# A change to a kernel

A Trainium2 kernel in Tile. Each change is traced through the code before it is run; then its result is given, and at the end why.

## The inputs

From the reference program:

~~~python
D_MODEL = 1024
BATCH = 1
SEQ = 2048
DEPTH = 1
DEC_BATCH = 8
DEC_SEQ = 1
PAST_LEN = 1024
PAGE_SIZE = 128
HEAD_DIM = 128
HEADS_PER_GROUP = 4
GROUPS = ((128, 1), (512, 4), (2048, 16))
N_GROUPS = len(GROUPS)
N_HEADS = N_GROUPS * HEADS_PER_GROUP
ATTN_QKV = N_HEADS * HEAD_DIM
ATTN_OUT = HEADS_PER_GROUP * HEAD_DIM
CONV_CH = D_MODEL // 2
CONV_WIDTH = 31
ALPHA = (2.0 * DEPTH) ** 0.25
BETA = (8.0 * DEPTH) ** -0.25
LN_EPS = 1e-5
NEG = -1e30
IN_SIZES = (ATTN_QKV, ATTN_QKV, ATTN_QKV, ATTN_OUT, 2 * CONV_CH, CONV_CH, D_MODEL, D_MODEL)
IN_COLS = sum(IN_SIZES)
SPLIT_POINTS = tuple(int(s) for s in np.cumsum(IN_SIZES)[:-1])
kernel_name = "hybrid_dilated_swa_conformer_conv_decode_step"
_first_inputs = setup_inputs
_narrow_inputs = setup_inputs
~~~

The reference program's inputs, by name, type and shape:

~~~text
x_prompt: float32 [1, 2048, 1024]
x_sample: float32 [8, 1, 1024]
c_prompt: float32 [1, 1024]
c_sample: float32 [8, 1024]
cache_kv_w128: float32 [8, 128, 2, 4, 128]
cache_kv_w512: float32 [8, 512, 2, 4, 128]
cache_kv_w2048: float32 [8, 1024, 2, 4, 128]
state_conv: float32 [8, 30, 512]
w_c: float32 [1024, 3072]
b_c: float32 [3072]
w_in: float32 [1024, 8704]
b_in: float32 [8704]
conv_w: float32 [31, 512]
conv_b: float32 [512]
conv_norm_g: float32 [512]
conv_norm_b: float32 [512]
w_pa: float32 [512, 1024]
w_pb: float32 [512, 1024]
w_o: float32 [1024, 1024]
ln_g: float32 [1024]
ln_b: float32 [1024]
~~~

## The kernel

This version passes the check below. Parts that the changes do not touch are left out, as marked.

~~~python
import math
from contextlib import ExitStack
import concourse.bass as bass
import concourse.tile as tile
from concourse import mybir
from concourse._compat import with_exitstack
F32 = mybir.dt.float32
F32R = mybir.dt.float32r
AF = mybir.ActivationFunctionType
OP = mybir.AluOpType
AX = mybir.AxisListType
PSUM = bass.MemoryType.PSUM
DRAM = bass.MemoryType.DRAM
P = 128
D = 1024
L = 2048
NB = 8
T = L + NB
KT = D // P
GROUPS = ((128, 1), (512, 4), (2048, 16))
NKEY = (128, 128, 64)
ALPHA = 2.0 ** 0.25
EPS = 1e-5
QSC = 128.0 ** -0.5
BIG = 1e30
UNITS = ((0, 0, 512), (1, 0, 512), (2, 0, 512), (3, 0, 256), (3, 256, 264))
C_Q, C_K, C_V, C_GA, C_UA, C_UG, C_GB, C_MA, C_MB = 0, 12, 24, 36, 40, 44, 48, 52, 60
K_ID, K_TB, K_SB, K_OH, K_END = 0, 128, 384, 707, 771
def slope(g, j):
    return 2.0 ** (-8.0 * (4 * g + j + 1) / 12.0)
def f32(ap):
    return ap.bitcast(F32)
@with_exitstack
def hybrid_layer(ctx: ExitStack, tc: tile.TileContext, I, O):
    nc = tc.nc
    ctx.enter_context(tc.manual_schedule())
    PE, ACT, DVE, POOL = nc.tensor, nc.scalar, nc.vector, nc.gpsimd
    def ld(out, in_):
        nc.sync.dma_start(out, in_)
    clock = {"pe": 0.0, "dve": 0.0}
    def cost(ap, per=1.17, fix=60):
        n = 1
        for s in ap.shape[1:]:
            n *= s
        clock["dve"] += (fix + per * n) / 1000.0
    def vts(out, a, s1, s2, op0, op1=None):
        cost(out, 0.8)
        if op1 is None:
            DVE.tensor_scalar(out, a, s1, None, op0=op0)
        else:
            DVE.tensor_scalar(out, a, s1, s2, op0=op0, op1=op1)
    def vtt(out, a, b, op):
        cost(out)
        DVE.tensor_tensor(out, a, b, op=op)
    def vstt(out, a, s, b, op0, op1):
        cost(out)
        DVE.scalar_tensor_tensor(out, a, s, b, op0=op0, op1=op1)
    def vred(out, a, op, negate=False):
        cost(a)
        DVE.tensor_reduce(out, a, axis=AX.X, op=op, negate=negate)
    def vcopy(out, a):
        cost(out, 1.0)
        DVE.tensor_copy(out, a)
    post = []
    def later(fn):
        post.append(fn)
    def flush():
        fns, post[:] = post[:], []
        for fn in fns:
            fn()
    cst = ctx.enter_context(tc.tile_pool(name="cst", bufs=1))
    hp = ctx.enter_context(tc.tile_pool(name="hp", bufs=1))
    dp = ctx.enter_context(tc.tile_pool(name="dp", bufs=1, space=DRAM))
    wa = ctx.enter_context(tc.tile_pool(name="wa", bufs=2))
    psA_cm = tc.tile_pool(name="psA", bufs=1, space=PSUM)
    psA = psA_cm.__enter__()
    def ps(tag, shape=(P, 512)):
        bufs = {"pm": 3, "S": 2, "PT": 2, "U": 1}[tag]
        return psA.tile(list(shape), F32, name="ps_" + tag, tag=tag, bufs=bufs)
    kc = cst.tile([P, K_SB], F32, name="kc")
    ld(kc, I["consts"][:, :K_SB])
    ident = kc[:, K_ID:K_ID + P]
    tab = kc[:, K_TB:K_TB + 256]
    mhalf = cst.tile([P, 1], F32, name="mhalf")
    DVE.memset(mhalf, -0.5)
    orow = [dp.tile([L, 3, 130], F32, name=f"orow{j}") for j in range(4)]
    og_d = dp.tile([4, P, T], F32, name="og_d")
    cg_d = dp.tile([4, P, T], F32, name="cg_d")
    tm_d = dp.tile([8, P, T], F32, name="tm_d")
    tn_d = dp.tile([8, P, T], F32, name="tn_d")
    smp_d = dp.tile([3, 3, 32, P], F32, name="smp_d")
    gate_d = dp.tile([9, D], F32, name="gate_d")
    def h_tiles(x):
        return [hp.tile([P, KT, 512 if c < 3 else 520], F32R, name=f"h{c}{x}", tag=f"h{c}{x}") for c in range(4)]
    raws, wts = {}, {}
    def w_load(col):
        r = wa.tile([P, 1056], F32, name="raw", tag="raw")[:, :D].rearrange("p (k n) -> p k n", n=P)
        ld(r, I["w_in"][:, col * P:(col + 1) * P].rearrange("(k p) n -> p k n", p=P))
        raws[col] = r
    def w_split(col):
        r = raws.pop(col)
        wH = wa.tile([P, KT, P], F32R, name="wH", tag="wH")
        wL = wa.tile([P, 1056], F32R, name="wL", tag="wL")[:, :D].rearrange("p (k n) -> p k n", n=P)
        ACT.activation(wH, r, AF.Copy)
        POOL.tensor_tensor(wL, r, f32(wH), op=OP.subtract)
        wts[col] = (wH, wL)
    seq = [("ma", 0, 0)]
# ... lines 108 to 119 left out
    n_mid = len(seq)
    seq += [("gb", 2, 0), ("gb", 3, 0)]
    def col_of(t):
        kind, a, b = t
        if kind in "qkv":
            return {"q": C_Q, "k": C_K, "v": C_V}[kind] + 4 * a + b
        return {"ga": C_GA, "ua": C_UA, "ug": C_UG, "gb": C_GB, "ma": C_MA, "mb": C_MB}[kind] + a
    st_cm = tc.tile_pool(name="st", bufs=1, side="right")
    st = st_cm.__enter__()
    ctok = st.tile([9, D], F32, name="ctok", tag="ctok")
    nc.scalar.dma_start(ctok[0:1, :], I["c_prompt"])
    nc.scalar.dma_start(ctok[1:9, :], I["c_sample"])
    def big(name):
        return st.tile([P, D], F32, name=name, tag="big", bufs=12)
    order = [(h, k) for h in range(2) for k in range(KT)]
    wcs, xs = {}, {}
    def wc_load(half, kt):
        wcs[half, kt] = big("wc")
        ld(wcs[half, kt], I["w_c"][kt * P:(kt + 1) * P, half * D:(half + 1) * D])
    def x_load(tt):
        xs[tt] = big("xs")
        ld(xs[tt], I["x_prompt"][0, tt * P:(tt + 1) * P, :])
    for hk in order[:12]:
        wc_load(*hk)
    bnat = st.tile([92, P], F32, name="bnat")
    nc.scalar.dma_start(bnat[0:68, :], I["b_in"].rearrange("(n p) -> n p", p=P))
    nc.scalar.dma_start(bnat[68:92, :], I["b_c"].rearrange("(n p) -> n p", p=P))
    cwn = st.tile([34, 512], F32, name="cwn")
    nc.scalar.dma_start(cwn[0:31, :], I["conv_w"])
    for r, nm in enumerate(("conv_b", "conv_norm_g", "conv_norm_b")):
        nc.scalar.dma_start(cwn[31 + r:32 + r, :], I[nm].rearrange("(o n) -> o n", o=1))
    cT = cst.tile([P, KT, 9], F32, name="cT")
    cHL = st.tile([P, KT, 18], F32R, name="cHL")
    pc = ps("PT", (P, KT, 9))
    for kt in range(KT):
# ... lines 155 to 158 left out
    bT = cst.tile([P, 92], F32, name="bT")
# ... lines 160 to 162 left out
    hbT = cst.tile([P, 68], F32, name="hbT")
    DVE.tensor_scalar(hbT, bT[:, 0:68], 0.5, None, op0=OP.mult)
    qbT = cst.tile([P, 12], F32, name="qbT")
    DVE.tensor_scalar(qbT, bT[:, 0:12], QSC, None, op0=OP.mult)
    cwT = cst.tile([P, 4, 34], F32, name="cwT")
    pw = ps("U", (P, 4, 34))
    for i in range(4):
        PE.transpose(pw[:, i, :], cwn[:, i * P:(i + 1) * P], ident[:34, :34])
    DVE.tensor_copy(cwT, pw)
    cgb = cst.tile([P, 4, 2], F32, name="cgb")
    DVE.tensor_scalar(cgb, cwT[:, :, 32:34], 0.5, None, op0=OP.mult)
    cgb4 = cst.tile([P, 4, 2], F32, name="cgb4")
    DVE.tensor_scalar(cgb4, cwT[:, :, 32:34], 0.25, None, op0=OP.mult)
    wcH = hp.tile([P, 4, D], F32R, name="wcH", tag="h3H")
    wcL = hp.tile([P, 4, D], F32R, name="wcL", tag="h3L")
    modT = [cst.tile([P, KT, 9], F32, name=f"modT{h}") for h in range(2)]
    for h in range(2):
        pmod = [ps("S", (18, 512)) for _ in range(2)]
        for kt in range(KT):
            i = h * KT + kt
            w = wcs.pop((h, kt))
            H, Lo = wcH[:, i % 4, :], wcL[:, i % 4, :]
            ACT.activation(H, w, AF.Copy)
            (POOL if i % 3 == 2 else DVE).tensor_tensor(Lo, w, f32(H), op=OP.subtract)
            if i + 12 < len(order):
                wc_load(*order[i + 12])
            if i == 4:
                w_load(col_of(seq[0]))
                for tt in range(4):
                    x_load(tt)
            for n in range(2):
                ns = slice(n * 512, (n + 1) * 512)
                PE.matmul(pmod[n], cHL[:, kt, :], H[:, ns], start=kt == 0, stop=False, skip_group_check=True)
                PE.matmul(pmod[n][0:9], cHL[:, kt, 0:9], Lo[:, ns], start=False, stop=kt == KT - 1, skip_group_check=True)
        mrow = st.tile([18, D], F32, name="mrow", tag="ctok")
        DVE.tensor_copy(mrow[:, 0:512], pmod[0])
        ACT.activation(mrow[:, 512:D], pmod[1], AF.Copy)
        pt = ps("PT", (P, KT, 18))
        for kt in range(KT):
            PE.transpose(pt[:, kt, :], mrow[:, kt * P:(kt + 1) * P], ident[:18, :18])
        bias = bT[:, 68 + KT * h:68 + KT * (h + 1)][:, :, None].to_broadcast([P, KT, 9])
        DVE.scalar_tensor_tensor(modT[h], pt[:, :, 0:9], float(h), bias, op0=OP.add, op1=OP.add)
        DVE.tensor_tensor(modT[h], modT[h], pt[:, :, 9:18], op=OP.add)
    shT, s1T = modT
    for tt in range(4, 12):
        x_load(tt)
    w_split(col_of(seq[0]))
    w_load(col_of(seq[1]))
    hH, hL = h_tiles("H"), h_tiles("L")
    def h_step(c, kt):
        px = ps(("S", "PT")[kt % 2])
        for i in range(4):
            PE.transpose(px[:, i * P:(i + 1) * P], xs[4 * c + i][:, kt * P:(kt + 1) * P], ident)
        H, Lo = hH[c][:, kt, 0:512], hL[c][:, kt, 0:512]
        tmp = st.tile([P, 512], F32, name="htmp", tag="htmp", bufs=3)
        DVE.tensor_scalar(tmp, px, s1T[:, kt, 0:1], shT[:, kt, 0:1], op0=OP.mult, op1=OP.add)
        ACT.activation(H, tmp, AF.Copy)
        (POOL if kt % 2 else DVE).tensor_tensor(Lo, tmp, f32(H), op=OP.subtract)
        if kt == KT - 1:
            for i in range(4):
                xs.pop(4 * c + i)
    def h_samples():
        xsm = st.tile([9, D], F32, name="xsm", tag="ctok")[:NB]
        ld(xsm, I["x_sample"].rearrange("b s d -> b (s d)"))
        px = ps("U", (P, KT, NB))
        for kt in range(KT):
            PE.transpose(px[:, kt, :], xsm[:, kt * P:(kt + 1) * P], ident[:NB, :NB])
        tmp = st.tile([P, KT, NB], F32, name="hs")
        DVE.tensor_tensor(tmp, px, s1T[:, :, 1:9], op=OP.mult)
        DVE.tensor_tensor(tmp, tmp, shT[:, :, 1:9], op=OP.add)
        ACT.activation(hH[3][:, :, 512:520], tmp, AF.Copy)
        DVE.tensor_tensor(hL[3][:, :, 512:520], tmp, f32(hH[3][:, :, 512:520]), op=OP.subtract)
    sqkv = {n: cst.tile([P, 3, 32], F32, name="s" + n) for n in "qkv"}
    sga = cst.tile([P, 4, NB], F32, name="sga")
    us = cst.tile([P, 4, NB], F32, name="us")
    oT = cst.tile([P, 4, NB], F32, name="oT")
    def products(p, col, c, n0, n, kt):
        wH, wL = wts[col]
        for x, (a, b) in enumerate(((wH, hH), (wH, hL), (wL, hH))):
            PE.matmul(p[:, :n], a[:, kt, :], b[c][:, kt, n0:n0 + n], start=kt == 0 and x == 0, stop=kt == KT - 1 and x == 2)
    pend = []
    def settle():
        fns, pend[:] = pend[:], []
        for fn in fns:
            fn()
    def unit(col, c, n0, n, ev, late=False):
        p = ps("pm")
        for kt in range(KT):
            products(p, col, c, n0, n, kt)
        clock["pe"] += 24 * n / 2400.0
        settle()
        if late:
            pend.append(lambda: ev(p, c, n0, n))
        else:
            ev(p, c, n0, n)
    def permuted(dst, g, c, n0, n):
        if g == 0:
            return dst[:, c * 512 + n0:c * 512 + n0 + n]
        if g == 1:
            v = dst.rearrange("p (r c i) -> p r c i", r=4, c=4)
            return v[:, :, c, n0 // 4:(n0 + n) // 4].rearrange("p r i -> p i r")
        v = dst.rearrange("p (r i) -> p r i", r=16)
        t0 = c * 512 + n0
        return v[:, :, t0 // 16:(t0 + n) // 16].rearrange("p r i -> p i r")
    def ev_qkv(kind, g, j, dst):
        idx = 4 * g + j
        col = {"q": C_Q, "k": C_K, "v": C_V}[kind] + idx
        bias = qbT[:, idx:idx + 1] if kind == "q" else bT[:, col:col + 1]
        sc = QSC if kind == "q" else 1.0
        def ev(p, c, n0, n):
            npr = min(n, 512 * (c + 1) - 512 * c - n0)
            src = p[:, :npr]
            if g:
                src = src.rearrange("p (i r) -> p i r", r=4 if g == 1 else 16)
            ACT.activation(permuted(dst, g, c, n0, npr), src, AF.Identity, bias=bias, scale=sc)
            if n > npr:
                ACT.activation(sqkv[kind].rearrange("p g (b j) -> p g b j", j=4)[:, g, :, j], p[:, npr:n], AF.Identity,
                               bias=bias, scale=sc)
        return ev
    def ev_merge(dst_d, d, col, pool, tag="ev", bufs=2):
        def ev(p, c, n0, n):
            e = pool.tile([P, 512], F32, name="ev", tag=tag, bufs=bufs)
            ACT.activation(e[:, :n], p[:, :n], AF.Tanh, bias=hbT[:, col:col + 1], scale=0.5)
            later(lambda: ld(dst_d[d, :, c * 512 + n0:c * 512 + n0 + n], e[:, :n]))
        return ev
    def ev_ga(j, pool, otp):
        col = C_GA + j
        def ev(p, c, n0, n):
            npr = min(n, 512 - n0)
            th = pool.tile([P, 512], F32, name="th", tag="th", bufs=1)
            ACT.activation(th[:, :n], p[:, :n], AF.Tanh, bias=hbT[:, col:col + 1], scale=0.5)
            e = pool.tile([P, 512], F32, name="ev", tag="ev", bufs=2)
            ACT.activation(e[:, :n], p[:, :n], AF.Identity, bias=bT[:, col:col + 1])
            if n > npr:
                vstt(sga[:, j, :], th[:, npr:n], 1.0, e[:, npr:n], OP.add, OP.mult)
            po = otp(c, n0, npr)
            vtt(e[:, :npr], e[:, :npr], po, OP.mult)
            vstt(e[:, :npr], th[:, :npr], 1.0, e[:, :npr], OP.add, OP.mult)
            later(lambda: ld(og_d[j, :, c * 512 + n0:c * 512 + n0 + npr], e[:, :npr]))
        return ev
    def batches(g):
        if g == 0:
            return [[(n, n > 0) for n in range(2 * b, 2 * b + 2)] for b in range(8)]
        if g == 1:
            out = [[(4 * r, False) for r in range(4)]]
            for c in range(1, 4):
                for r in (0, 2):
                    out.append([(4 * r + c, True), (4 * (r + 1) + c, True)])
            return out
        return [[(r, False) for r in range(4 * b, 4 * b + 4)] for b in range(4)]
    def orow_ap(g, j, blks):
        b0, nb = blks[0][0], len(blks)
        if g == 0:
            return orow[j][:].rearrange("(n q) g x -> q n g x", q=P)[:, b0:b0 + nb, g, :]
        if g == 1:
            v = orow[j][:].rearrange("(c q r) g x -> c q r g x", c=4, r=4)
            r0, c0 = b0 // 4, b0 % 4
            return v[c0, :, r0:r0 + nb, g, :]
        return orow[j][:].rearrange("(q r) g x -> q r g x", r=16)[:, b0:b0 + nb, g, :]
    def attention(g, j, hi, Q, K, V):
# ... lines 323 to 325 left out
        def segs(blks):
            o, s = [], 0
            for b, prev in blks:
                o.append((b, prev, s))
                s += 2 if prev else 1
            return o
        def s_qk(i):
            S = ps("S", (P, 4, P))
# ... lines 334 to 338 left out
            X = ra.tile([P, 4, P], F32, name="X", tag="X", bufs=2)
            mz = ra.tile([P, 4, 2], F32, name="mz", tag="mz", bufs=4)
# ... lines 341 to 356 left out
        def s_tr(i):
            X, mz = stt[i]
            ns = sum(2 if p else 1 for _, p in bts[i])
            pt = ps("PT", (P, 4, P))
            for s in range(ns):
                PE.transpose(pt[:, s, :], X[:, s, :], ident)
            clock["pe"] += 0.11 * ns
            Y = ra.tile([P, 4, P], F32, name="Y", tag="Y", bufs=2)
            ACT.activation(Y[:, :ns, :], pt[:, :ns, :], AF.Copy)
            stt[i][0] = Y
        def s_pv(i):
            Y, mz = stt.pop(i)
            nb = len(bts[i])
            U = ps("U", (P, 4, P))
# ... lines 371 to 376 left out
            Uo = ra.tile([P, 4, 130], F32, name="Uo", tag="Uo", bufs=2)
# ... lines 378 to 391 left out
    def kv_out(which, g, j, r0, nr):
        if g == 0:
            return O["kv_w128_prompt"][0, :, which, j, :][:, None, :]
        if g == 1:
            return O["kv_w512_prompt"][0, :, which, j, :].rearrange("(i r) d -> i r d", r=4)[:, r0:r0 + nr, :]
        return O["kv_w2048_prompt"][0, :, which, j, :].rearrange("(i r) d -> i r d", r=16)[:, r0:r0 + nr, :]
    def k_rows(g, j, K):
        grp = {0: [[15]], 1: [[3, 7, 11, 15]], 2: [list(range(4 * i, 4 * i + 4)) for i in range(4)]}[g]
        for i, bl in enumerate(grp):
            pt = ps("PT", (P, 4, P))
            for s, b in enumerate(bl):
                PE.transpose(pt[:, s, :], K[:, b * P:(b + 1) * P], ident)
            Y = ra.tile([P, 4, P], F32, name="Y", tag="Y", bufs=2)
            nb = len(bl)
            vcopy(Y[:, :nb, :], pt[:, :nb, :])
            later(lambda Y=Y, i=i, nb=nb: ld(kv_out(0, g, j, 4 * i if g == 2 else 0, nb), Y[:, :nb, :]))
            yield
    def v_rows(g, j, vT, V):
        for i in range(4):
            pt = ps("PT", (P, 4, P))
            for s in range(4):
                PE.transpose(pt[:, s, :], vT[:, (4 * i + s) * P:(4 * i + s + 1) * P], ident)
            vcopy(V[:, 4 * i:4 * i + 4, :], pt)
            if i % 2:
                if i == 3:
                    bl = {0: slice(15, 16), 1: slice(3, 16, 4), 2: slice(0, 16)}[g]
                    later(lambda: ld(kv_out(1, g, j, 0, {0: 1, 1: 4, 2: 16}[g]), V[:, bl, :]))
                yield
    def combiner(j, bufs, pool):
        ov = orow[j][:].rearrange("(n q) g x -> q n (g x)", q=P)
        part = {}
        def load(c):
            o = bufs[c % 2].rearrange("p (n g x) -> p n g x", n=4, g=3)
            ld(o.rearrange("p n g x -> p n (g x)"), ov[:, 4 * c:4 * c + 4, :])
            part[c] = o
        def work(c):
            o = part[c]
            sm = pool.tile([P, 32], F32, name="cs", tag="cs", bufs=2)
            M, R = sm[:, 0:4], sm[:, 4:8]
            F = sm[:, 8:20].rearrange("p (n g) -> p n g", g=3)
            Z = sm[:, 20:32].rearrange("p (n g) -> p n g", g=3)
# ... lines 433 to 445 left out
        def out(c, n0, npr):
            po = ps("S")
            for i in range(npr // P):
                PE.transpose(po[:, i * P:(i + 1) * P], part[c][:, n0 // P + i, 0, 0:P], ident)
            clock["pe"] += 0.44
            return po[:, :npr]
        return load, work, out
    lane = []
    done = set()
    def mark(gen, *names):
        yield from gen
        done.update(names)
    def step_lane():
        while lane:
            try:
                next(lane[0])
                return True
            except StopIteration:
                lane.pop(0)
        return False
    def guard(name):
        while name not in done:
            flush()
            assert step_lane() or name in done, name
    conv_lane = []
    def ga_tile(i, j, bufs, pool, ticks):
        load, work, out = combiner(j, bufs, pool)
        ev = ev_ga(j, pool, out)
        load(0)
        load(1)
        for k, (c, n0, n) in enumerate(UNITS):
# ... lines 477 to 486 left out
    def conv_step():
        while conv_lane:
            try:
                next(conv_lane[0])
                return True
            except StopIteration:
                conv_lane.pop(0)
        if ("conv", 3) in done and "tail" not in done:
            done.add("tail")
            lane.append(mark(conv_samples(), "csamp"))
            lane.append(conv_norm())
        return False
    def tick():
        flush()
        step_lane()
        if "csamp" in done:
            step_lane()
        clock["dve"] = max(clock["dve"], clock["pe"] - 8)
        while clock["dve"] < clock["pe"]:
            if not conv_step():
                break
    def prefetch(i, k):
        if k == 1 and i + 1 < len(seq):
            w_split(col_of(seq[i + 1]))
            if i + 2 < len(seq):
                w_load(col_of(seq[i + 2]))
    col = col_of(seq[0])
    ev = ev_merge(tm_d, 0, col, st, "htmp", 3)
    steps = [(c, kt) for c in range(4) for kt in range(KT)]
    AHEAD = 3
    for s in range(len(steps) + AHEAD):
        if s < len(steps):
            h_step(*steps[s])
            if s == KT - 1:
                for tt in range(12, 16):
                    x_load(tt)
            if s == 2 * KT:
                h_samples()
        if s >= AHEAD:
            c, kt = steps[s - AHEAD]
            parts = [(n0, n) for cc, n0, n in UNITS if cc == c]
            if kt == 0:
                pcur = [ps("pm") for _ in parts]
            for p, (n0, n) in zip(pcur, parts):
                products(p, col, c, n0, n, kt)
            if kt == KT - 1:
                flush()
                for p, (n0, n) in zip(pcur, parts):
                    ev(p, c, n0, n)
                prefetch(0, c)
    flush()
    st_cm.__exit__(None, None, None)
    ra_cm = tc.tile_pool(name="ra", bufs=2, side="right")
    ra = ra_cm.__enter__()
    hd = {n: ra.tile([P, L], F32, name="hd_" + n, tag="hd_" + n, bufs=1) for n in ("k0", "k1", "q", "v")}
    Vn = ra.tile([P, 16, P], F32, name="hd_V", tag="hd_V", bufs=1)
    for i in range(1, n_attn):
        kind, a, b = seq[i]
        col = col_of(seq[i])
# ... lines 546 to 568 left out
        for k, (c, n0, n) in enumerate(UNITS):
# ... lines 570 to 584 left out
    r4 = ctx.enter_context(tc.tile_pool(name="r4", bufs=1, side="right"))
    rb_cm = tc.tile_pool(name="rb", bufs=1, side="right")
    rb = rb_cm.__enter__()
    stg = rb.tile([P, 2 * D], F32, name="stg")
    ys = {}
    def ytile(i, dt=F32):
        return r4.tile([P, 2112], dt, name=f"y{i}", tag=f"y{i}")
    def evt(tag="ev", bufs=2):
        return r4.tile([P, 528], F32, name=tag, tag=tag, bufs=bufs)
    def rows_bcast(ap, n):
        return ap.rearrange("(o n) -> o n", o=1).to_broadcast([n, ap.shape[0]])
    def s_attn():
        y2, y3 = ytile(2), ytile(3)
        nat = [y2[:32, 384 * n:384 * (n + 1)].rearrange("p (g d) -> p g d", g=3) for n in range(3)]
        SC = y2[:, 1152:1248].rearrange("p (g r) -> p g r", g=3)
        PT = y2[:, 1248:1344].rearrange("p (g r) -> p g r", g=3)
        Sr = y2[:32, 1344:1667]
        SB = y2[:32, 1667:1990]
        ms = y2[:32, 1990:1998]
        OH = y2[:, 2000:2064].rearrange("p (b m) -> p b m", b=NB)
        ld(SB, I["consts"][:32, K_SB:K_SB + 323])
        ld(OH.rearrange("p b m -> p (b m)"), I["consts"][:, K_OH:K_OH + 64])
        for n, nm in enumerate("qkv"):
            pt = ps("PT", (32, 3, P))
# ... lines 609 to 614 left out
        for g, nm in enumerate(("kv_w128_sample", "kv_w512_sample", "kv_w2048_sample")):
# ... lines 616 to 619 left out
        def rows(g, w, b0, nb):
            v = caches[g][b0:b0 + nb, 0:NKEY[g] * GROUPS[g][1]:GROUPS[g][1], w, :, :]
            return v.rearrange("b r j d -> r b (j d)")
        def k_load(i):
            g, bp = work[i]
            h = i % 2
            kk = y3[:NKEY[g], h * D:(h + 1) * D]
            ld(kk.rearrange("p (b x) -> p b x", b=2), rows(g, 0, 2 * bp, 2))
            qq = stg[:NKEY[g], h * D:(h + 1) * D]
            ld(qq, rows_bcast(smp_d[0, g, 8 * bp:8 * bp + 8, :].rearrange("r d -> (r d)"), NKEY[g]))
            return kk, qq
# ... lines 631 to 639 left out
        def v_load(b):
            t = (y3, stg)[b % 2][:, 0:1536].rearrange("p (g x) -> p g x", g=3)
            for g in range(3):
                ld(t[:NKEY[g], g:g + 1, :], rows(g, 1, b, 1))
            return t
        vt = [v_load(0)]
        pS = ps("PT", (32, 320))
# ... lines 647 to 653 left out
        ACT.activation(Sr, Sr, AF.Exp, bias=ms[:, 0:1], accum_out=ms[:, 1:2])
# ... lines 655 to 658 left out
        pt = ps("PT", (P, 96))
# ... lines 660 to 689 left out
        pt = ps("PT", (P, 64))
# ... lines 691 to 695 left out
        pg = [ps("S", (9, 512)) for _ in range(2)]
        bcg, gr = y3[:9, 0:D], y3[:9, D:2 * D]
        ld(bcg, rows_bcast(I["b_c"][2 * D:3 * D], 9))
        def g_load(kt):
            t = stg[:, (kt % 2) * D:(kt % 2 + 1) * D]
            ld(t, I["w_c"][kt * P:(kt + 1) * P, 2 * D:3 * D])
            return t
        nxt = [g_load(0), g_load(1)]
        yield
        for kt in range(KT):
# ... lines 706 to 717 left out
    def u_rows(i, u):
        pt = ps("PT", (30, 256))
        PE.transpose(pt[:, 0:P], u[:, L:L + 30], ident)
        PE.transpose(pt[:NB, P:2 * P], us[:, i, :], ident)
        e = stg[:30, 256 * i:256 * (i + 1)]
        vcopy(e[:, 0:P], pt[:, 0:P])
        vcopy(e[:NB, P:2 * P], pt[:NB, P:2 * P])
        later(lambda: ld(O["conv_prompt"][0, :, i * P:(i + 1) * P], e[:, 0:P]))
        later(lambda: ld(O["conv_sample"][:, 29, i * P:(i + 1) * P], e[:NB, P:2 * P]))
        yield
    def conv(i, u):
        if i >= 2:
            guard("samples")
        y = ys[i] = ytile(i)
        cw = cwT[:, i, :]
        vts(y[:, :L], u[:, 0:L], cw[:, 0:1], cw[:, 31:32], OP.mult, OP.add)
        yield
        for t in range(1, 31):
            vstt(y[:, :L], u[:, t:t + L], cw[:, t:t + 1], y[:, :L], OP.mult, OP.add)
            yield
        done.add(("conv", i))
# ... lines 739 to 744 left out
            pt = ps("PT", (P, 240))
# ... lines 746 to 755 left out
    def rstd_of(sm, m):
        POOL.tensor_scalar(sm[:m, 2:3], sm[:m, 1:2], EPS, None, op0=OP.add)
        POOL.tensor_tensor(sm[:m, 2:3], sm[:m, 2:3], mhalf[:m], op=OP.pow)
        vstt(sm[:m, 3:4], sm[:m, 0:1], -1.0, sm[:m, 2:3], OP.mult, OP.mult)
    def conv_norm():
        nrm = rb.tile([P, 2080], F32, name="nrm", tag="u", bufs=2)[:, :2048].rearrange("p (t n) -> p t n", t=4)
        for c in range(5):
            tt = [(c * 512 + P * k, P) for k in range(4)] if c < 4 else [(L, NB)]
            nt, n = (4, 512) if c < 4 else (1, NB)
            for k, (t0, m) in enumerate(tt):
                px = ps("S")
                for i in range(4):
                    PE.transpose(px[:m, i * P:(i + 1) * P], ys[i][:, t0:t0 + m], ident)
                sm = r4.tile([P, 4], F32, name="lnm", tag="lnm", bufs=4)
                st6 = r4.tile([P, 6], F32, name="ln6", tag="ln6", bufs=2)
# ... lines 771 to 781 left out
                pt = ps("PT")
# ... lines 783 to 793 left out
    def ev_glu(kind, i, col, u):
        def ev(p, c, n0, n):
            npr = min(n, 512 - n0)
            uv = u[:, 30 + c * 512 + n0:30 + c * 512 + n0 + npr]
            if kind == "ua":
                ACT.activation(uv, p[:, :npr], AF.Identity, bias=hbT[:, col:col + 1], scale=0.5)
                if n > npr:
                    ACT.activation(us[:, i, :], p[:, npr:n], AF.Identity, bias=hbT[:, col:col + 1], scale=0.5)
                return
            th = evt()
            ACT.activation(th[:, :n], p[:, :n], AF.Tanh, bias=hbT[:, col:col + 1], scale=0.5)
            vstt(uv, th[:, :npr], 1.0, uv, OP.add, OP.mult)
            if n > npr:
                vstt(us[:, i, :], th[:, npr:n], 1.0, us[:, i, :], OP.add, OP.mult)
        return ev
    def ev_gb(i, col):
        def ev(p, c, n0, n):
            th = evt("th", 1)
            t0 = c * 512 + n0
            ACT.activation(th[:, :n], p[:, :n], AF.Tanh, bias=hbT[:, col:col + 1], scale=0.5)
            e = evt()
            vstt(e[:, :n], p[:, :n], bT[:, col:col + 1], ys[i][:, t0:t0 + n], OP.add, OP.mult)
            vstt(e[:, :n], th[:, :n], 1.0, e[:, :n], OP.add, OP.mult)
            later(lambda: ld(cg_d[i, :, t0:t0 + n], e[:, :n]))
        return ev
    lane.append(mark(s_attn(), "samples"))
    utile = {}
    for i in range(n_attn, n_mid):
        kind, a, _ = seq[i]
        col = col_of(seq[i])
        if kind == "ua":
# ... lines 825 to 828 left out
            u = utile[a] = rb.tile([P, 2080], F32, name="u", tag="u", bufs=2)
# ... lines 830 to 833 left out
        elif kind in ("ma", "mb"):
            ev = ev_merge(tm_d if kind == "ma" else tn_d, a, col, r4)
        elif kind == "ga":
# ... lines 837 to 839 left out
            ub = rb.tile([P, 2080], F32, name="cmb", tag="u", bufs=2)
# ... lines 841 to 844 left out
        for k, (c, n0, n) in enumerate(UNITS):
# ... lines 846 to 866 left out
    rc = ctx.enter_context(tc.tile_pool(name="rc", bufs=1, side="right"))
    oH, oL, bH, bL = (rc.tile([P, 4, 264], F32R, name=n) for n in ("oH", "oL", "bH", "bL"))
    gs = rc.tile([NB, D], F32, name="gs")
    wC = {}
    pieces = []
    for nm, k0, tag in (("w_pa", 0, 0), ("w_pb", 0, 1), ("w_o", 0, 2), ("w_o", 4, 3)):
        for k in range(4):
            pieces.append((nm, k0 + k, tag, k))
    praw = {}
    def p_load(x):
        nm, kt, tag, k = pieces[x]
        r = wa.tile([P, 1056], F32, name="raw", tag="raw")[:, :D]
        ld(r, I[nm][kt * P:(kt + 1) * P, :])
        praw[x] = r
    def p_split(x):
        nm, kt, tag, k = pieces[x]
        if k == 0:
            wC[tag] = (hp.tile([P, 4, D], F32R, name=f"wc{tag}H", tag=f"h{tag}H"),
                       hp.tile([P, 4, D], F32R, name=f"wc{tag}L", tag=f"h{tag}L"))
        H, Lo = (t[:, k, :] for t in wC[tag])
        r = praw.pop(x)
        ACT.activation(H, r, AF.Copy)
        (DVE if k % 2 else POOL).tensor_tensor(Lo, r, f32(H), op=OP.subtract)
        if x + 2 < len(pieces):
            p_load(x + 2)
    def oc_load(cc):
        t0, n = 256 * cc, 256 if cc < 7 else 264
        for src, H, Lo, eng in ((og_d, oH, oL, DVE), (cg_d, bH, bL, POOL)):
            r = rc.tile([P, 4, 264], F32, name="ocr", tag="ocr")
            ld(r[:, :, :n], src[:].rearrange("j p t -> p j t")[:, :, t0:t0 + n])
            ACT.activation(H[:, :, :n], r[:, :, :n], AF.Copy)
            eng.tensor_tensor(Lo[:, :, :n], r[:, :, :n], f32(H[:, :, :n]), op=OP.subtract)
    pair = [("gb", 2), ("gb", 3)]
    w_split(col_of(seq[n_mid + 1]))
    evs = [ev_gb(a, C_GB + a) for _, a in pair]
    p_load(0)
    p_load(1)
    x_next = 0
    for k, (c, n0, n) in enumerate(UNITS):
        for z in range(2):
            unit(C_GB + 2 + z, c, n0, n, evs[z])
            flush()
            u = 2 * k + z
            lim = {1: 2, 2: 4, 3: 6, 4: 8, 5: 10, 6: 12, 9: 14}.get(u, 0)
            while x_next < lim:
                p_split(x_next)
                x_next += 1
            if u == 5:
                oc_load(0)
    flush()
    psA_cm.__exit__(None, None, None)
    psC = ctx.enter_context(tc.tile_pool(name="psC", bufs=4, space=PSUM))
    yH, yL = ytile(0, F32R), ytile(1, F32R)
    yH, yL = (t.rearrange("p (d n) -> p d n", d=8) for t in (yH, yL))
    yc2, yc3 = ytile(2), ytile(3)
    gate, lng, lnb = yc2[:, 0:D], yc2[:, D:2 * D], yc3[:, 0:D]
    def m_load(cc, h):
        t0, n = 256 * cc, 256 if cc < 7 else 264
        out = []
        for src in (tm_d, tn_d):
            t = wa.tile([P, 1056], F32, name="mrg", tag=("wL", "raw")[h]).rearrange("p (d n) -> p d n", d=4)
            ld(t[:, :, :n], src[4 * h:4 * h + 4, :, t0:t0 + n].rearrange("d p t -> p d t"))
            out.append(t)
        return out
    xbuf = [wa.tile([P, D], F32, name="xr", tag="wH") for _ in range(2)] + [yc3[:, D:2 * D]]
    toks = [(t * P, P) for t in range(16)] + [(L, NB)]
    xt = {}
    def xr_load(t):
        t0, m = toks[t]
        b = xbuf[t % 3][:m]
        ld(b, I["x_prompt"][0, t0:t0 + m, :] if m == P else I["x_sample"].rearrange("b s d -> b (s d)"))
        xt[t] = b
    mg = m_load(0, 0)
    def epilogue(t, py):
        t0, m = toks[t]
        x = xt.pop(t)
        gt = gate if m == P else gs
        st = r4.tile([P, 2, 6], F32, name="st", tag="st", bufs=2)
        sm = r4.tile([P, 4], F32, name="lnm", tag="lnm", bufs=4)
        for h in range(2):
            hs = slice(h * 512, (h + 1) * 512)
            tmp = evt("th", 1)
            vtt(tmp[:m, :512], py[h][:m], gt[:m, hs], OP.mult)
            vstt(x[:, hs], x[:, hs], ALPHA, tmp[:m, :512], OP.mult, OP.add)
            DVE.bn_stats(st[:m, h, :], x[:, hs])
        DVE.bn_aggr(sm[:m, 0:2], st[:m])
        rstd_of(sm, m)
        ACT.activation(x, x, AF.Identity, bias=sm[:m, 3:4], scale=sm[:m, 2:3])
        POOL.tensor_tensor(x, x, lng[:m], op=OP.mult)
        POOL.tensor_tensor(x, x, lnb[:m], op=OP.add)
        dst = O["y_prompt"][0, t0:t0 + m, :] if m == P else O["y_sample"].rearrange("b s d -> b (s d)")
        def store():
            ld(dst, x)
            if t + 3 < len(toks):
                xr_load(t + 3)
        later(store)
    for cc in range(8):
        n = 256 if cc < 7 else 264
        mgn = []
        for d in range(8):
            pp = [psC.tile([P, 512], F32, name="pab", tag="pab") for _ in range(2)]
# ... lines 968 to 974 left out
            e1, e2 = evt(), pp[1]
            tm, tn = mg[2 * (d // 4)][:, d % 4, :n], mg[2 * (d // 4) + 1][:, d % 4, :n]
            vstt(e1[:, :n], tm, 1.0, pp[0][:, :n], OP.add, OP.mult)
            vstt(e2[:, :n], tn, 1.0, pp[1][:, :n], OP.add, OP.mult)
            vtt(e1[:, :n], e1[:, :n], e2[:, :n], OP.add)
            ACT.activation(yH[:, d, :n], e1[:, :n], AF.Copy)
            vtt(yL[:, d, :n], e1[:, :n], f32(yH[:, d, :n]), OP.subtract)
            if cc == 0 and d < 2:
                p_split(14 + d)
                if d:
                    mg += m_load(0, 1)
                    for t in range(3):
                        xr_load(t)
                    ld(gate, rows_bcast(gate_d[0], P))
                    ld(lng, rows_bcast(I["ln_g"], P))
                    ld(lnb, rows_bcast(I["ln_b"], P))
                    ld(gs, gate_d[1:9, :])
            if d == 3:
                flush()
            if cc < 7 and d in (4, 7):
                mgn += m_load(cc + 1, d // 5)
        mg = mgn
        if cc < 7:
            oc_load(cc + 1)
        for t in [2 * cc, 2 * cc + 1] + ([16] if cc == 7 else []):
            c0 = toks[t][0] - 256 * cc
            m = toks[t][1]
            py = [psC.tile([P, 512], F32, name="py", tag="py") for _ in range(2)]
            for d in range(8):
                wH, wL = (w[:, d % 4, :] for w in wC[2 + d // 4])
                first, last = d == 0, d == 7
                for a, w, f, l in ((yH, wH, first, False), (yH, wL, False, False), (yL, wH, False, last)):
# ... lines 1007 to 1010 left out
_INS = ["x_prompt", "x_sample", "c_prompt", "c_sample", "cache_kv_w128", "cache_kv_w512", "cache_kv_w2048", "state_conv",
        "w_c", "b_c", "w_in", "b_in", "conv_w", "conv_b", "conv_norm_g", "conv_norm_b", "w_pa", "w_pb", "w_o", "ln_g",
        "ln_b"]
_OUTS = [("y_prompt", (1, L, D)), ("y_sample", (NB, 1, D)), ("kv_w128_prompt", (1, 128, 2, 4, 128)),
# ... lines 1015 to 1032 left out
def kernel(**inputs):
# ... lines 1034 to 1039 left out
    I = {n: nc.dram_tensor(n, a.shape, mybir.dt.from_np(a.dtype), kind="ExternalInput").ap() for n, a in arrays.items()}
    O = {n: nc.dram_tensor(n, s, F32, kind="ExternalOutput").ap() for n, s in _OUTS}
# ... lines 1042 to 1046 left out
~~~

## The check

Each version is built for the chip and then run in the instruction-level simulator with its race detector on. The run must end, and the outputs must be finite and agree with the reference within bounds. A version can fail by a data race, a semaphore race, a deadlock, NaN or inf, wrong values, a read of memory that it has not written, or a refusal by the build. The simulator fills memory that was never written with NaN and refuses most reads of bytes that still belong to an earlier tile. Tile gives a tile its slot at its first write; tiles of one tag take their slots in the order in which the code first writes them, while other ready work may be reordered; a deadlock over slots is found when the kernel is built.

## Change 1, to the kernel above

~~~diff
--- before.py
+++ after.py
@@ -90,8 +90,8 @@
     tn_d = dp.tile([8, P, T], F32, name="tn_d")
     smp_d = dp.tile([3, 3, 32, P], F32, name="smp_d")
     gate_d = dp.tile([9, D], F32, name="gate_d")
-    def h_tiles(x):
-        return [hp.tile([P, KT, 512 if c < 3 else 520], F32R, name=f"h{c}{x}", tag=f"h{c}{x}") for c in range(4)]
+    def h_tiles(x, n, c0=0):
+        return [hp.tile([P, KT, 512 if c < 3 else 520], F32R, name=f"h{c}{x}", tag=f"h{c}{x}") for c in range(c0, c0 + n)]
     raws, wts = {}, {}
     def w_load(col):
         r = wa.tile([P, 1056], F32, name="raw", tag="raw")[:, :D].rearrange("p (k n) -> p k n", n=P)
@@ -129,17 +129,19 @@
     ctok = st.tile([9, D], F32, name="ctok", tag="ctok")
     nc.scalar.dma_start(ctok[0:1, :], I["c_prompt"])
     nc.scalar.dma_start(ctok[1:9, :], I["c_sample"])
-    def big(name):
-        return st.tile([P, D], F32, name=name, tag="big", bufs=12)
-    order = [(h, k) for h in range(2) for k in range(KT)]
+    order = [(b, h, k) for b in range(4) for h in range(2) for k in range(2)]
     wcs, xs = {}, {}
-    def wc_load(half, kt):
-        wcs[half, kt] = big("wc")
-        ld(wcs[half, kt], I["w_c"][kt * P:(kt + 1) * P, half * D:(half + 1) * D])
+    def wc_load(b, h, k):
+        wcs[b, h, k] = st.tile([P, 4, 256], F32, name="wc", tag="wc", bufs=4)
+        ld(wcs[b, h, k], I["w_c"][k * 512:(k + 1) * 512, h * D + b * 256:h * D + (b + 1) * 256].rearrange("(k p) n -> p k n", p=P))
     def x_load(tt):
-        xs[tt] = big("xs")
+        xs[tt] = st.tile([P, D], F32, name="xs", tag="xs", bufs=8)
         ld(xs[tt], I["x_prompt"][0, tt * P:(tt + 1) * P, :])
-    for hk in order[:12]:
+    for hk in order[:2]:
+        wc_load(*hk)
+    for tt in range(4):
+        x_load(tt)
+    for hk in order[2:4]:
         wc_load(*hk)
     bnat = st.tile([92, P], F32, name="bnat")
     nc.scalar.dma_start(bnat[0:68, :], I["b_in"].rearrange("(n p) -> n p", p=P))
@@ -173,51 +175,50 @@
     DVE.tensor_scalar(cgb, cwT[:, :, 32:34], 0.5, None, op0=OP.mult)
     cgb4 = cst.tile([P, 4, 2], F32, name="cgb4")
     DVE.tensor_scalar(cgb4, cwT[:, :, 32:34], 0.25, None, op0=OP.mult)
-    wcH = hp.tile([P, 4, D], F32R, name="wcH", tag="h3H")
-    wcL = hp.tile([P, 4, D], F32R, name="wcL", tag="h3L")
-    modT = [cst.tile([P, KT, 9], F32, name=f"modT{h}") for h in range(2)]
-    for h in range(2):
-        pmod = [ps("S", (18, 512)) for _ in range(2)]
-        for kt in range(KT):
-            i = h * KT + kt
-            w = wcs.pop((h, kt))
-            H, Lo = wcH[:, i % 4, :], wcL[:, i % 4, :]
+    wcH = hp.tile([P, 4, 4, 256], F32R, name="wcH", tag="h3H")
+    wcL = hp.tile([P, 4, 4, 256], F32R, name="wcL", tag="h3L")
+    modT = cst.tile([P, 2, KT, 9], F32, name="modT")
+    mbias = cst.tile([P, 2, KT], F32, name="mbias")
+    DVE.tensor_copy(mbias[:, 0, :], bT[:, 68:68 + KT])
+    DVE.tensor_scalar(mbias[:, 1, :], bT[:, 68 + KT:68 + 2 * KT], 1.0, None, op0=OP.add)
+    shT, s1T = modT[:, 0], modT[:, 1]
+    def mod_products(b, h, pmod):
+        for k in range(2):
+            i = 4 * b + 2 * h + k
+            w = wcs.pop((b, h, k))
+            H, Lo = wcH[:, i % 4], wcL[:, i % 4]
             ACT.activation(H, w, AF.Copy)
             (POOL if i % 3 == 2 else DVE).tensor_tensor(Lo, w, f32(H), op=OP.subtract)
-            if i + 12 < len(order):
-                wc_load(*order[i + 12])
-            if i == 4:
-                w_load(col_of(seq[0]))
-                for tt in range(4):
-                    x_load(tt)
-            for n in range(2):
-                ns = slice(n * 512, (n + 1) * 512)
-                PE.matmul(pmod[n], cHL[:, kt, :], H[:, ns], start=kt == 0, stop=False, skip_group_check=True)
-                PE.matmul(pmod[n][0:9], cHL[:, kt, 0:9], Lo[:, ns], start=False, stop=kt == KT - 1, skip_group_check=True)
-        mrow = st.tile([18, D], F32, name="mrow", tag="ctok")
-        DVE.tensor_copy(mrow[:, 0:512], pmod[0])
-        ACT.activation(mrow[:, 512:D], pmod[1], AF.Copy)
-        pt = ps("PT", (P, KT, 18))
-        for kt in range(KT):
-            PE.transpose(pt[:, kt, :], mrow[:, kt * P:(kt + 1) * P], ident[:18, :18])
-        bias = bT[:, 68 + KT * h:68 + KT * (h + 1)][:, :, None].to_broadcast([P, KT, 9])
-        DVE.scalar_tensor_tensor(modT[h], pt[:, :, 0:9], float(h), bias, op0=OP.add, op1=OP.add)
-        DVE.tensor_tensor(modT[h], modT[h], pt[:, :, 9:18], op=OP.add)
-    shT, s1T = modT
-    for tt in range(4, 12):
-        x_load(tt)
-    w_split(col_of(seq[0]))
-    w_load(col_of(seq[1]))
-    hH, hL = h_tiles("H"), h_tiles("L")
+            if i + 4 < len(order):
+                wc_load(*order[i + 4])
+            o = pmod[:, h * 256:(h + 1) * 256]
+            for x in range(4):
+                kt = 4 * k + x
+                PE.matmul(o, cHL[:, kt, :], H[:, x, :], start=kt == 0, stop=False, skip_group_check=True)
+                PE.matmul(o[0:9], cHL[:, kt, 0:9], Lo[:, x, :], start=False, stop=kt == KT - 1, skip_group_check=True)
+    def mod_finish(b, pmod):
+        mrow = st.tile([18, 512], F32, name="mrow", tag="ctok")
+        DVE.tensor_copy(mrow, pmod)
+        pt = ps("PT", (P, 2, 2, 18))
+        for x in range(4):
+            PE.transpose(pt[:, x // 2, x % 2, :], mrow[:, x * P:(x + 1) * P], ident[:18, :18])
+        m = modT[:, :, 2 * b:2 * b + 2, :]
+        DVE.tensor_tensor(m, pt[:, :, :, 0:9], mbias[:, :, 2 * b:2 * b + 2][:, :, :, None].to_broadcast([P, 2, 2, 9]), op=OP.add)
+        DVE.tensor_tensor(m, m, pt[:, :, :, 9:18], op=OP.add)
+    hH, hL = h_tiles("H", 3), h_tiles("L", 3)
+    h_low = []
     def h_step(c, kt):
         px = ps(("S", "PT")[kt % 2])
         for i in range(4):
             PE.transpose(px[:, i * P:(i + 1) * P], xs[4 * c + i][:, kt * P:(kt + 1) * P], ident)
         H, Lo = hH[c][:, kt, 0:512], hL[c][:, kt, 0:512]
-        tmp = st.tile([P, 512], F32, name="htmp", tag="htmp", bufs=3)
+        tmp = st.tile([P, 512], F32, name="htmp", tag="htmp", bufs=4)
         DVE.tensor_scalar(tmp, px, s1T[:, kt, 0:1], shT[:, kt, 0:1], op0=OP.mult, op1=OP.add)
         ACT.activation(H, tmp, AF.Copy)
-        (POOL if kt % 2 else DVE).tensor_tensor(Lo, tmp, f32(H), op=OP.subtract)
+        if h_low:
+            h_low.pop()()
+        eng = DVE if (8 * c + kt) % 3 == 2 else POOL
+        h_low.append(lambda: eng.tensor_tensor(Lo, tmp, f32(H), op=OP.subtract))
         if kt == KT - 1:
             for i in range(4):
                 xs.pop(4 * c + i)
@@ -249,6 +250,8 @@
         p = ps("pm")
         for kt in range(KT):
             products(p, col, c, n0, n, kt)
+            if kt == 3 and n > 300 and "csamp" in done:
+                step_lane()
         clock["pe"] += 24 * n / 2400.0
         settle()
         if late:
@@ -499,8 +502,6 @@
     def tick():
         flush()
         step_lane()
-        if "csamp" in done:
-            step_lane()
         clock["dve"] = max(clock["dve"], clock["pe"] - 8)
         while clock["dve"] < clock["pe"]:
             if not conv_step():
@@ -511,29 +512,54 @@
             if i + 2 < len(seq):
                 w_load(col_of(seq[i + 2]))
     col = col_of(seq[0])
-    ev = ev_merge(tm_d, 0, col, st, "htmp", 3)
+    ev = ev_merge(tm_d, 0, col, st, "htmp", 4)
     steps = [(c, kt) for c in range(4) for kt in range(KT)]
-    AHEAD = 3
-    for s in range(len(steps) + AHEAD):
-        if s < len(steps):
-            h_step(*steps[s])
-            if s == KT - 1:
-                for tt in range(12, 16):
-                    x_load(tt)
-            if s == 2 * KT:
-                h_samples()
-        if s >= AHEAD:
-            c, kt = steps[s - AHEAD]
-            parts = [(n0, n) for cc, n0, n in UNITS if cc == c]
-            if kt == 0:
-                pcur = [ps("pm") for _ in parts]
+    pcur = []
+    def first_products(s):
+        c, kt = steps[s]
+        parts = [(n0, n) for cc, n0, n in UNITS if cc == c]
+        if kt == 0:
+            pcur[:] = [ps("pm") for _ in parts]
+        for p, (n0, n) in zip(pcur, parts):
+            products(p, col, c, n0, n, kt)
+        if kt == KT - 1:
+            flush()
             for p, (n0, n) in zip(pcur, parts):
-                products(p, col, c, n0, n, kt)
-            if kt == KT - 1:
-                flush()
-                for p, (n0, n) in zip(pcur, parts):
-                    ev(p, c, n0, n)
-                prefetch(0, c)
+                ev(p, c, n0, n)
+            prefetch(0, c)
+    w_load(col)
+    at = 0
+    for b in range(4):
+        pmod = ps("S", (18, 512))
+        mod_products(b, 0, pmod)
+        while at < 2 * b:
+            first_products(at)
+            at += 1
+        mod_products(b, 1, pmod)
+        mod_finish(b, pmod)
+        if b == 0:
+            w_split(col)
+            w_load(col_of(seq[1]))
+            for tt in range(4, 8):
+                x_load(tt)
+        h_step(0, 2 * b)
+        h_step(0, 2 * b + 1)
+    for tt in range(8, 12):
+        x_load(tt)
+    hH += h_tiles("H", 1, 3)
+    hL += h_tiles("L", 1, 3)
+    for s in range(KT, len(steps)):
+        h_step(*steps[s])
+        if s == 2 * KT:
+            h_samples()
+            for tt in range(12, 16):
+                x_load(tt)
+        first_products(at)
+        at += 1
+    h_low.pop()()
+    while at < len(steps):
+        first_products(at)
+        at += 1
     flush()
     st_cm.__exit__(None, None, None)
     ra_cm = tc.tile_pool(name="ra", bufs=2, side="right")
@@ -872,62 +898,65 @@
     for nm, k0, tag in (("w_pa", 0, 0), ("w_pb", 0, 1), ("w_o", 0, 2), ("w_o", 4, 3)):
         for k in range(4):
             pieces.append((nm, k0 + k, tag, k))
-    praw = {}
+    wst = [ytile(0), ytile(1)]
+    praw = [wa.tile([P, 1056], F32, name="raw", tag="raw")[:, :D] for _ in range(2)]
+    praw += [wst[(x // 2) % 2][:, (x % 2) * D:(x % 2 + 1) * D] for x in range(14)]
     def p_load(x):
         nm, kt, tag, k = pieces[x]
-        r = wa.tile([P, 1056], F32, name="raw", tag="raw")[:, :D]
-        ld(r, I[nm][kt * P:(kt + 1) * P, :])
-        praw[x] = r
+        ld(praw[x], I[nm][kt * P:(kt + 1) * P, :])
     def p_split(x):
         nm, kt, tag, k = pieces[x]
         if k == 0:
             wC[tag] = (hp.tile([P, 4, D], F32R, name=f"wc{tag}H", tag=f"h{tag}H"),
                        hp.tile([P, 4, D], F32R, name=f"wc{tag}L", tag=f"h{tag}L"))
         H, Lo = (t[:, k, :] for t in wC[tag])
-        r = praw.pop(x)
-        ACT.activation(H, r, AF.Copy)
-        (DVE if k % 2 else POOL).tensor_tensor(Lo, r, f32(H), op=OP.subtract)
-        if x + 2 < len(pieces):
-            p_load(x + 2)
-    def oc_load(cc):
+        ACT.activation(H, praw[x], AF.Copy)
+        (DVE if k % 2 else POOL).tensor_tensor(Lo, praw[x], f32(H), op=OP.subtract)
+        if x >= 2 and x + 4 < len(pieces):
+            p_load(x + 4)
+    ocr = {}
+    def oc_load(cc, z):
         t0, n = 256 * cc, 256 if cc < 7 else 264
-        for src, H, Lo, eng in ((og_d, oH, oL, DVE), (cg_d, bH, bL, POOL)):
-            r = rc.tile([P, 4, 264], F32, name="ocr", tag="ocr")
-            ld(r[:, :, :n], src[:].rearrange("j p t -> p j t")[:, :, t0:t0 + n])
-            ACT.activation(H[:, :, :n], r[:, :, :n], AF.Copy)
-            eng.tensor_tensor(Lo[:, :, :n], r[:, :, :n], f32(H[:, :, :n]), op=OP.subtract)
-    pair = [("gb", 2), ("gb", 3)]
-    w_split(col_of(seq[n_mid + 1]))
-    evs = [ev_gb(a, C_GB + a) for _, a in pair]
-    p_load(0)
-    p_load(1)
-    x_next = 0
-    for k, (c, n0, n) in enumerate(UNITS):
-        for z in range(2):
-            unit(C_GB + 2 + z, c, n0, n, evs[z])
-            flush()
-            u = 2 * k + z
-            lim = {1: 2, 2: 4, 3: 6, 4: 8, 5: 10, 6: 12, 9: 14}.get(u, 0)
-            while x_next < lim:
-                p_split(x_next)
-                x_next += 1
-            if u == 5:
-                oc_load(0)
-    flush()
-    psA_cm.__exit__(None, None, None)
-    psC = ctx.enter_context(tc.tile_pool(name="psC", bufs=4, space=PSUM))
-    yH, yL = ytile(0, F32R), ytile(1, F32R)
-    yH, yL = (t.rearrange("p (d n) -> p d n", d=8) for t in (yH, yL))
-    yc2, yc3 = ytile(2), ytile(3)
-    gate, lng, lnb = yc2[:, 0:D], yc2[:, D:2 * D], yc3[:, 0:D]
+        r = ocr[z] = rc.tile([P, 4, 264], F32, name="ocr", tag="ocr")
+        ld(r[:, :, :n], (og_d, cg_d)[z][:].rearrange("j p t -> p j t")[:, :, t0:t0 + n])
+    def oc_split(cc, z):
+        n = 256 if cc < 7 else 264
+        (H, Lo), r = ((oH, oL), (bH, bL))[z], ocr.pop(z)
+        ACT.activation(H[:, :, :n], r[:, :, :n], AF.Copy)
+        (DVE, POOL)[z].tensor_tensor(Lo[:, :, :n], r[:, :, :n], f32(H[:, :, :n]), op=OP.subtract)
     def m_load(cc, h):
         t0, n = 256 * cc, 256 if cc < 7 else 264
         out = []
         for src in (tm_d, tn_d):
-            t = wa.tile([P, 1056], F32, name="mrg", tag=("wL", "raw")[h]).rearrange("p (d n) -> p d n", d=4)
+            t = wa.tile([P, 1056], F32, name="mrg", tag=("raw", "wL")[h]).rearrange("p (d n) -> p d n", d=4)
             ld(t[:, :, :n], src[4 * h:4 * h + 4, :, t0:t0 + n].rearrange("d p t -> p d t"))
             out.append(t)
         return out
+    w_split(col_of(seq[n_mid + 1]))
+    evs = [ev_gb(a, C_GB + a) for a in (2, 3)]
+    for x in range(6):
+        p_load(x)
+    todo = {1: ["oc_load(0, 0)"], 2: [0, 1], 3: [2, 3, "oc_split(0, 0)", "oc_load(0, 1)"], 4: [4, 5], 5: [6, 7, "m_load"],
+            6: [8, 9, "oc_split(0, 1)"], 7: [10], 8: [11], 9: [12]}
+    mg = []
+    for u in range(2 * len(UNITS)):
+        c, n0, n = UNITS[u // 2]
+        unit(C_GB + 2 + u % 2, c, n0, n, evs[u % 2])
+        flush()
+        for x in todo.get(u, ()):
+            if x == "m_load":
+                mg = m_load(0, 0)
+            elif isinstance(x, int):
+                p_split(x)
+            else:
+                (oc_load if "load" in x else oc_split)(0, int(x[-2]))
+    flush()
+    psA_cm.__exit__(None, None, None)
+    psC = ctx.enter_context(tc.tile_pool(name="psC", bufs=4, space=PSUM))
+    yH, yL = ytile(2, F32R), ytile(3, F32R)
+    yH, yL = (t.rearrange("p (d n) -> p d n", d=8) for t in (yH, yL))
+    yc2, yc3 = ytile(0), ytile(1)
+    gate, lng, lnb = yc2[:, 0:D], yc2[:, D:2 * D], yc3[:, 0:D]
     xbuf = [wa.tile([P, D], F32, name="xr", tag="wH") for _ in range(2)] + [yc3[:, D:2 * D]]
     toks = [(t * P, P) for t in range(16)] + [(L, NB)]
     xt = {}
@@ -936,7 +965,6 @@
         b = xbuf[t % 3][:m]
         ld(b, I["x_prompt"][0, t0:t0 + m, :] if m == P else I["x_sample"].rearrange("b s d -> b (s d)"))
         xt[t] = b
-    mg = m_load(0, 0)
     def epilogue(t, py):
         t0, m = toks[t]
         x = xt.pop(t)
@@ -952,8 +980,11 @@
         DVE.bn_aggr(sm[:m, 0:2], st[:m])
         rstd_of(sm, m)
         ACT.activation(x, x, AF.Identity, bias=sm[:m, 3:4], scale=sm[:m, 2:3])
-        POOL.tensor_tensor(x, x, lng[:m], op=OP.mult)
-        POOL.tensor_tensor(x, x, lnb[:m], op=OP.add)
+        for h in range(2) if t >= 15 else (None,):
+            hs = slice(0, D) if h is None else slice(h * 512, (h + 1) * 512)
+            eng = DVE if h == 0 else POOL
+            eng.tensor_tensor(x[:, hs], x[:, hs], lng[:m, hs], op=OP.mult)
+            eng.tensor_tensor(x[:, hs], x[:, hs], lnb[:m, hs], op=OP.add)
         dst = O["y_prompt"][0, t0:t0 + m, :] if m == P else O["y_sample"].rearrange("b s d -> b (s d)")
         def store():
             ld(dst, x)
@@ -979,9 +1010,9 @@
             vtt(e1[:, :n], e1[:, :n], e2[:, :n], OP.add)
             ACT.activation(yH[:, d, :n], e1[:, :n], AF.Copy)
             vtt(yL[:, d, :n], e1[:, :n], f32(yH[:, d, :n]), OP.subtract)
-            if cc == 0 and d < 2:
-                p_split(14 + d)
-                if d:
+            if cc == 0 and d < 3:
+                p_split(13 + d)
+                if d == 0:
                     mg += m_load(0, 1)
                     for t in range(3):
                         xr_load(t)
@@ -995,8 +1026,10 @@
                 mgn += m_load(cc + 1, d // 5)
         mg = mgn
         if cc < 7:
-            oc_load(cc + 1)
-        for t in [2 * cc, 2 * cc + 1] + ([16] if cc == 7 else []):
+            for z in range(2):
+                oc_load(cc + 1, z)
+                oc_split(cc + 1, z)
+        for t in [2 * cc, 2 * cc + 1] if cc < 7 else [16, 14, 15]:
             c0 = toks[t][0] - 256 * cc
             m = toks[t][1]
             py = [psC.tile([P, 512], F32, name="py", tag="py") for _ in range(2)]
~~~

### Trace

1. Hunks in order.
- `h_tiles(x, n, c0)`: h tiles made in two parts; tags `h0..h3` H/L in `hp` (bufs=1).
- `w_c` loaded as 16 blocks [P,4,256], tag `wc` bufs=4; `xs` gets its own tag, bufs=8.
- Modulation split into `mod_products`/`mod_finish`; one `pmod` bank (tag S) holds two groups; new `modT`, `mbias`; `htmp` bufs 4; the `Lo` subtract deferred through `h_low`.
- `step_lane()` moved from `tick` into `unit` at kt == 3.
- First-column loop rewritten with `first_products(at)`, interleaved with b = 0..3.
- Tail: `praw` staged in `raw` and `wst` (y0, y1); `oc_load`/`oc_split`; `mrg` tags swapped; `todo` table; `yH/yL` on y2/y3, `yc2/yc3` on y0/y1.
- Epilogue split by halves for t >= 15; `p_split(13 + d)`; last order [16, 14, 15].

2. Space in `st`. Before: `big` 12 × 4 KiB = 48 KiB. After: `wc` 4 × 4096 B plus `xs` 8 × 4096 B = 48 KiB. `htmp` adds 2048 B and `mbias` holds 64 B. Growth is small; no total can be formed.

3. `wc` and `xs` slots. Blocks 0..3 are loaded first; `wc_load(*order[i + 4])` follows the two reads of block i, up to i = 11 loading block 15. `xs` 0..7 fill eight slots. `x_load(8..11)` stands after `h_step(0, 7)`, and `x_load(12..15)` at s = 16 after chunk 1 ended at s = 15. Each load has a slot whose readers come earlier in the code.

4. `pmod`: does the h = 1 `start` spoil the h = 0 sum? The Trainium skill, page "PSUM — Partial Sum Buffer", states that a first matmul clears the written-bits of the whole bank on its quadrants but leaves the data. The h = 0 group ends at kt = 7 inside `mod_products(b, 0, pmod)`, before h = 1 begins on columns 256:512, and matmuls complete in program order. The `first_products` matmuls in between go to a `pm` tile. Columns 0:256 keep their finished sum.

5. `mod_finish` indices. `mrow` block x holds half x // 2, columns b·256 + (x % 2)·128, which is kt = 2b + x % 2. `pt[:, x // 2, x % 2, :]` matches `modT[:, :, 2b:2b+2, :]`. The `+1.0` sits in `mbias[:, 1, :]`, as `float(h)` did. Each DVE op has one PSUM input. `h_step(0, 2b)` and `h_step(0, 2b+1)` read `s1T`, `shT` at the kt just written. `h_samples` at s = 16 reads all eight, written by b = 3.

6. Who writes `hL[0][:, kt]` before `products` reads it? The writer is now deferred: `if h_low: h_low.pop()()` then `h_low.append(lambda: eng.tensor_tensor(Lo, tmp, f32(H), ...))`. The `Lo` of a step is traced only in the next `h_step`. The reader is the x = 1 term `(wH, hL)`, `b[c][:, kt, n0:n0 + n]`. By hand:
- b = 0: `while at < 0` runs nothing. `h_step(0,0)` queues Lo0. `h_step(0,1)` emits Lo0 and queues Lo1.
- b = 1: `while at < 2` runs `first_products(0)`, reading `hL[0][:, 0]`, written. It then runs `first_products(1)`, reading `hL[0][:, 1, 0:512]`. Lo1 is still in `h_low`. It is emitted in `h_step(0,2)`, at the end of b = 1.
- b = 2: at = 2, 3; Lo3 is still queued.
- b = 3: at = 4, 5; Lo5 is still queued.

7. Following it to the end. `hL[0]` gets its slot at Lo0, which covers bytes 0:2048 of each partition. The matmul reads bytes 2048:4096. `h0L` has no earlier tile in the printed code (`wcL` uses `h3L`), so nothing has written those bytes. Tile tracks accesses in trace order, so it sees read then write and holds Lo1 behind the matmul. The accesses are ordered, which makes this no race, and the read precedes the write on every schedule. It repeats for kt = 3 and kt = 5. The content would go through `ev_merge` into `tm_d[0]`, tokens 0:512.

8. The second loop. At s = 8, `h_step` emits Lo7 and `first_products(6)` follows; at trails s by two, so at s = 31, at = 29. `h_low.pop()()` emits Lo31 before at = 30, 31. This part is covered. `hH[3]` on `h3H` is first written in `h_samples`, after the last reads of `wcH` at b = 3. `w_split(col)` at b == 0 precedes `first_products(0)`. `htmp` holds a pending `tmp`, the current one and the `ev` tiles within four slots.

9. `step_lane()` inside `unit`. The printed `conv_norm` lines take `S` and `PT`, not the open `pm` tile, so the accumulation group keeps its own bank. The rest of `conv_norm` and `conv_samples` is left out.

10. Tail weights. `praw[2 + x]` is `wst[(x // 2) % 2]`, half x % 2: pieces 2,3 on y0; 4,5 on y1; 6,7 on y0 again. `p_load(x + 4)` follows `p_split(x)` on the same half. The new `wC` tags: `p_split(0)` at u = 2 after chunk 0's units u = 0, 1; `p_split(4)` at u = 4; `p_split(8)` at u = 6; `p_split(12)` at u = 9 after the last `h3` read. `m_load(0, 0)` at u = 5 takes both `raw` slots, freed by splits 0 and 1 at u = 2. `oc_load(0, 1)` at u = 3 reads `cg_d` columns 0:256, whose rows 2 and 3 are stored by the flushes after u = 0 and u = 1, and follows `oc_split(0, 0)` on the single `ocr` slot.

11. Can `ld(gate, ...)` deadlock on y0? `yc2 = ytile(0)` is first written at cc = 0, d = 0, while pieces 14 and 15 (x = 12, 13, both `wst[0]`) are split only at d = 1 and d = 2. The load must wait for that release. The splits need `p_load(14)` and `p_load(15)`, issued at u = 7 and u = 8. The printed work of d = 1, 2 needs `mg[0:2]`, loaded at u = 5. No printed line of those trips waits on a DMA queued behind `gate`. Lines 968 to 974 are left out. `xr_load(2)` and `lnb` use y1, whose last reader `p_split(13)` stands just before. No cycle appears in the printed lines.

12. Epilogue. `xt[16]` is loaded by token 13's `store`, flushed at d == 3 of cc = 7, into `xbuf[1]`; 14 and 15 use `xbuf[2]` and `xbuf[0]`. For t = 16, c0 = 2048 − 1792 = 256 and m = 8, inside n = 264. The DVE and POOL halves touch disjoint SBUF columns.

13. Weighing. A slot deadlock on y0 would show at build, but step 11 found no cycle, so it is only a remote possibility. The fault of steps 6 and 7 is certain on every schedule and comes early: `first_products(1)` reads `hL[0][:, 1, 0:512]` before its deferred subtract is traced. NaN would follow from it downstream, but the first event is the read itself. The forecast is a failure by a read of memory that was never written.

Verdict before the run: it reads memory that it has not written, or goes out of bounds (chance of passing: 2 in 100).

### Result

The version read memory that it had not written, or went out of bounds.

~~~text
RuntimeError: Attempt to read data for sbuf tensor h0L_157 (id: 34) accessed memory that's uninitialized
~~~

## Trying a fix

Steps 6 and 7 found this fault. The `h0L_157` of the message is the tile named `h0L`, `hL[0]`: `first_products(1)` reads its kt = 1 part while Lo1 waits in `h_low`. The repair here emits the pending subtract before the `while at < 2 * b` loop; that one place also covers kt = 3 and 5.

~~~diff
--- before.py
+++ after.py
@@ -533,4 +533,6 @@
         pmod = ps("S", (18, 512))
         mod_products(b, 0, pmod)
+        if h_low:
+            h_low.pop()()
         while at < 2 * b:
             first_products(at)
~~~

Lo1, Lo3 and Lo5 are now traced before their products; Lo7 still falls to `h_step(1, 0)`, ahead of `first_products(7)`. The list is empty at b = 0, and `h_step` tests it too, so no subtract is lost or doubled. No tile is added and `tmp` is released sooner. The failing run had passed the build, which speaks against a slot deadlock on y0. A later fault in the tail or in left-out lines could still have been hidden. Chance of passing: 88 in 100.

The patched version passed the check.

The run confirms that emitting the pending subtract before `while at < 2 * b` cures the fault; the patched version was not run on a chip. It gives up the deferral for Lo1, Lo3 and Lo5, which no longer follow the next step's `DVE.tensor_scalar` and `ACT.activation`. A pop after `h_step(0, 2 * b + 1)` would serve too. The hunks of the tail passed only together with the rest, so none is proven alone.

## Why change 1 failed

The rule comes from the code: `h_step` traces only the previous step's subtract and queues its own, so after it returns, its own slice of `hL` has no writer yet. A loop that consumes slices in between may run only up to the last subtract traced. The message gives no offset, so the kt = 1 slice is likely the read it stopped at.

Before the change, `Lo` was written inside the same `h_step`, and `products` ran three steps behind (`AHEAD = 3`).

A chip would be harmed too: by the code's order the matmul multiplies leftover SBUF bytes in place of the low part, and the sum goes into `tm_d[0]` (not run).

The trace in hindsight. The forecast was right, and step 6 decided it by running the `h_low` queue against `at`. One slip did not touch the forecast: step 2 lists `mbias` under the space in `st`, but it is a tile of `cst`.

Steps 9 and 11 rested partly on left-out lines. Step 7's "`h0L` has no earlier tile" held for the printed code only, and the message's word "uninitialized" agrees with it. The trace named no second fault, and none showed. The patched version keeps the `yc2, yc3 = ytile(0), ytile(1)` line of step 11 and builds, which settles the slot doubt there; it also keeps the shared `pmod` bank of step 4 and passes in the simulator.

To carry over. When a change defers a write into a queue that the next step drains, recount the bound of every loop that consumes those slices against the last write actually traced, not against the last step called.
